# A change to a kernel

A Trainium2 kernel in raw Bass. Each change is traced through the code before it is run; then its result is given, and at the end why.

## The inputs

From the reference program:

~~~python
D_MODEL = 1024
BATCH = 1
SEQ = 2048
DEPTH = 1
CHUNK = 64
Q_BLOCK = 128
D_MIX = D_MODEL
D_ATTN = D_MIX // 2
D_RWKV = D_MIX - D_ATTN
DH_A = 64
DV_A = 2 * DH_A
H_A = D_ATTN // DV_A
ROT_DIM = DH_A // 4
ROPE_THETA = 500000.0
QK_NORM_EPS = 1e-6
SUBLN_EPS = 1e-5
RWKV_HEAD = 64
H_R = D_RWKV // RWKV_HEAD
DECAY_LORA = 64
AAA_LORA = 64
GATE_LORA = 128
LN_X_EPS = 64e-5
RWKV_COLS = 3 * D_RWKV + DECAY_LORA + AAA_LORA + GATE_LORA
D_IN = 3 * D_ATTN + RWKV_COLS
N_GROUPS = 4
EXPERTS_PER_GROUP = 8
N_EXPERTS = N_GROUPS * EXPERTS_PER_GROUP
TOP_K = 2
D_EXPERT = 512
MOE_BLOCK = 128
NORM_EPS = 1e-6
kernel_name = 'hymba_diffattn_rwkv7_hmoe_block'
_drawn_inputs = setup_inputs
def setup_inputs(seed: int = 0) -> dict:
    key = jax.random.key(seed)
    ks = iter(jax.random.split(key, 32))
    f32 = jnp.float32
    L = DEPTH
    nrm = lambda shape, sc: jax.random.normal(next(ks), shape, f32) * sc
    uni = lambda shape, lo, hi: jax.random.uniform(next(ks), shape, f32, lo, hi)
    return {
        'x': nrm((BATCH, SEQ, D_MODEL), 1.0),
        'ln1_g': 1.0 + nrm((L, D_MODEL), 0.02),
        'w_in': nrm((L, D_MODEL, D_IN), D_MODEL ** -0.5),
        'q_norm_g': 1.0 + nrm((L, DH_A), 0.02),
        'k_norm_g': 1.0 + nrm((L, DH_A), 0.02),
        'lambda_q1': nrm((L, DH_A), 0.1),
        'lambda_k1': nrm((L, DH_A), 0.1),
        'lambda_q2': nrm((L, DH_A), 0.1),
        'lambda_k2': nrm((L, DH_A), 0.1),
        'subln_g': 1.0 + nrm((L, DV_A), 0.02),
        'shift_mu': uni((L, RWKV_COLS), 0.0, 1.0),
        'w0': uni((L, D_RWKV), -6.5, -1.5),
        'w_lora_up': nrm((L, DECAY_LORA, D_RWKV), 0.1),
        'a0': nrm((L, D_RWKV), 0.1),
        'a_lora_up': nrm((L, AAA_LORA, D_RWKV), AAA_LORA ** -0.5),
        'g_lora_up': nrm((L, GATE_LORA, D_RWKV), GATE_LORA ** -0.5),
        'k_k': 0.85 + nrm((L, D_RWKV), 0.02),
        'k_a': 1.0 + nrm((L, D_RWKV), 0.02),
        'r_k': nrm((L, D_RWKV), 0.1),
        'ln_x_g': 1.0 + nrm((L, D_RWKV), 0.02),
        'ln_x_b': nrm((L, D_RWKV), 0.02),
        'w_out': nrm((L, D_MIX, D_MODEL), D_MIX ** -0.5),
        'ln2_g': 1.0 + nrm((L, D_MODEL), 0.02),
        'w_router_group': nrm((L, D_MODEL, N_GROUPS), D_MODEL ** -0.5),
        'b_router_group': nrm((L, N_GROUPS), 0.01),
        'w_router_expert': nrm((L, D_MODEL, N_EXPERTS), D_MODEL ** -0.5),
        'b_router_expert': nrm((L, N_EXPERTS), 0.01),
        'w_exp_gate': nrm((L, N_EXPERTS, D_MODEL, D_EXPERT), D_MODEL ** -0.5),
        'w_exp_up': nrm((L, N_EXPERTS, D_MODEL, D_EXPERT), D_MODEL ** -0.5),
        'w_exp_down': nrm((L, N_EXPERTS, D_EXPERT, D_MODEL), D_EXPERT ** -0.5),
    }
def setup_inputs(seed=0):
    import zlib
    import numpy as np
    out = dict(_drawn_inputs(seed))
    spreads = {}
    factors = {'k_norm_g': 8.992,
     'lambda_q1': 64.0,
     'w_lora_up': 2.739,
     'a0': 2.672,
     'k_k': 10.58,
     'k_a': 3.524,
     'ln_x_g': 9.498,
     'ln_x_b': 3.942,
     'b_router_group': 18.569,
     'b_router_expert': 13.527,
     'q_norm_g': 2.687,
     'lambda_k2': 3.045,
     'subln_g': 4.393,
     'ln2_g': 3.472}
    for name, (base, spread) in spreads.items():
        noise = np.random.default_rng([zlib.crc32(name.encode()), seed]).standard_normal(out[name].shape)
        drawn = base * np.exp(spread * noise) if base else spread * noise
        out[name] = __import__('jax').numpy.asarray(drawn.astype(out[name].dtype))
    for name, factor in factors.items():
        out[name] = (out[name] * factor).astype(out[name].dtype)
    return out
~~~

## The kernel

This version passes the check below. Parts that the changes do not touch are left out, as marked.

~~~python
from contextlib import ExitStack
import concourse.bass as bass
from concourse import mybir
import numpy as np
F32 = mybir.dt.float32
I32 = mybir.dt.int32
U32 = mybir.dt.uint32
ACT = mybir.ActivationFunctionType
ALU = mybir.AluOpType
AX = mybir.AxisListType.X
P = 128
D = 1024
S = 2048
KC = D // P
GT = 256
# ... lines 16 to 21 left out
NPAIR = 4
C = 64
NCH = S // C
CPG = GT // C
ROW = 5 * C + 1
# ... lines 27 to 40 left out
class Pool:
    def __init__(self, nc, ctx, tag):
        self.nc, self.ctx, self.tag = nc, ctx, tag
    def sb(self, name, shape, dt=F32):
        return self.ctx.enter_context(self.nc.sbuf_tensor(f"{self.tag}_{name}", shape, dt))
    def ps(self, name, shape, dt=F32):
        return self.ctx.enter_context(self.nc.psum_tensor(f"{self.tag}_{name}", shape, dt))
# ... lines 48 to 51 left out
        self.sem, self.turn, self.per, self.n = sem, turn, per, 0
# ... lines 53 to 62 left out
def wide(ap, n):
    return ap.unsqueeze(2).broadcast_to([ap.shape[0], ap.shape[1], n])
def middle(ap, n):
    return ap.unsqueeze(1).broadcast_to([ap.shape[0], n, ap.shape[1]])
MAIN = [("mix", 12), ("mix", 13)]
for _p in range(NPAIR):
# ... lines 69 to 74 left out
for _p in range(NPAIR):
# ... lines 76 to 88 left out
def project(nc, io, dr):
    with ExitStack() as ctx:
# ... lines 91 to 128 left out
        tp = m.ps("tp", [P, KC, P])
        big = [m.ps(f"big{i}", [P, 512]) for i in range(2)]
        aux_a = [m.ps(f"aux_a{i}", [P, 512]) for i in range(2)]
        aux_d = [m.ps(f"aux_d{i}", [P, 512]) for i in range(2)]
# ... lines 133 to 159 left out
        s_apart = m.sem("apart")
# ... lines 161 to 165 left out
        s_dve = m.sem("dve")
# ... lines 167 to 182 left out
        def _(sp):
# ... lines 184 to 200 left out
            with sp.Fori(0, NG) as g:
                sp.wait_ge(s_qo, 8 * g + 1)
                sp.dma_start(cosin[:, :, :], io["c_cosin"][:, :, bass.ds(g * GT, GT)]).then_inc(s_cs, 16)
                for j, (kind, i) in enumerate(MAIN):
                    if j in X_TURN:
                        t = X_TURN[j]
                        sp.wait_ge(s_tp, XT * (g + 1) + t + 1)
                        sp.dma_start(xt[:, t, :], io["x"][bass.ds(g * GT + 2 * GT + t * P, P), :]).then_inc(s_x[t], 16)
                    for what, p in AUX_A[j]:
                        if what == "g":
                            sp.wait_ge(s_aa_free, NA * g + ORDER_A.index((what, p)) + 3)
                            sp.dma_start(dr["g"][p, :, bass.ds(g * GT, GT)], gout[:, :]).then_inc(o_g, 16)
                        if what == "kk":
                            sp.wait_ge(s_prep, 4 * g + p + 2)
                            sp.dma_start(dr["chunks"][bass.ds(g * CPG, CPG), :, p, :].rearrange("c p n -> p c n"),
                                         st[:, :, :]).then_inc(o_st, 16)
                    for what, p in AUX_D[j]:
                        if what == "bonus":
                            sp.wait_ge(s_ad_free, ND * g + ORDER_D.index((what, p)) + 3)
                            sp.dma_start(dr["bonus"][p, :, bass.ds(g * GT, GT)], bon[:, :]).then_inc(o_bon, 16)
                    for p in TURNS[j]:
                        sp.wait_ge(s_qo, 8 * g + p + 2)
                        sp.dma_start(dr["qk"][p, :, bass.ds(g * GT, GT)], qo[:, :]).then_inc(o_q, 16)
                    if kind == "v":
                        sp.wait_ge(s_evac, NM * g + j + 3)
                        sp.dma_start(dr["v"][bass.ds(g * GT + i * P, P), :], vo[:, :]).then_inc(o_v, 16)
# ... lines 227 to 239 left out
        def _(pe):
            pe.wait_ge(s_first, 32)
            pe.wait_ge(s_ncol, 1)
            pe.sem_inc(s_main, 1)
# ... lines 244 to 301 left out
        def _(act):
            act.sem_inc(s_evac, 2)
            act.sem_inc(s_aa_free, 2)
            act.sem_inc(o_g, 16)
            act.sem_inc(o_v, 16)
# ... lines 307 to 376 left out
        def _(dve):
            for sem, n in ((s_xnT, 1), (s_mixed, 2), (s_prep, 1), (s_qn, 2), (s_qo, 1), (s_ad_free, 2),
                           (o_st, 16), (o_bon, 16), (o_q, 16)):
                dve.sem_inc(sem, n)
# ... lines 381 to 395 left out
            def group(g, half):
                ch = Count(s_dve, g, 2 * RT - 14 + 4 * 7 + 8 * 3)
# ... lines 398 to 400 left out
                for j, (kind, i) in enumerate(MAIN):
# ... lines 402 to 455 left out
                    for p in TURNS[j]:
# ... lines 457 to 460 left out
                        dve.sem_inc(s_apart, 1)
# ... lines 462 to 495 left out
def width(u):
# ... lines 497 to 523 left out
def attend(nc, io, dr, keep):
    with ExitStack() as ctx:
# ... lines 526 to 539 left out
        sums = m.sb("sums", [P, RE, 2, 4])
# ... lines 541 to 543 left out
        sc = [m.ps(f"sc{n}", [P, 2, SEG]) for n in range(2)]
        ptp = [m.ps(f"ptp{n}", [P, SEG]) for n in range(2)]
        op = [m.ps(f"op{n}", [P, 512]) for n in range(2)]
# ... lines 547 to 563 left out
        s_dve = m.sem("dve")
        block = ctx.enter_context(nc.Block())
        STEPS = attention_steps()
        def after(eng, sem, n):
            if n > 0:
                eng.wait_ge(sem, n)
        @block.sync
        def _(sp):
            def load(h):
                x = h % 2
                after(sp, s_sc, NU_H * (h - 1))
                sp.dma_start(qT[x][:, :], dr["qk"][h]).then_inc(s_ld[x], 16)
                sp.dma_start(kT[x][:, :], dr["qk"][h + H_A]).then_inc(s_ld[x], 16)
                after(sp, s_pv, NU_H * (h - 1))
# ... lines 578 to 585 left out
        def _(pe):
            pe.wait_ge(s_const, 48)
            for kind, u in STEPS:
                if kind == "scores":
                    t, s = UNITS[u]
                    h, i, w = t // NT, t % NT, width(u)
                    if u == first_unit(h * NT):
                        pe.wait_ge(s_ld[h % 2], 32 * (h // 2) + 32)
                    after(pe, s_exp, u - 1)
                    halves = [slice(64 * c, 64 * c + 64) for c in range(2)]
                    diag = s == i // 4
                    for c, rows in enumerate(halves):
                        ins = pe.matmul(sc[u % 2][:, c, 0:w], qT[h % 2][rows, i * P:(i + 1) * P],
                                        kT[h % 2][rows, s * SEG:s * SEG + w], start=True, stop=not diag)
                    if diag:
                        for c, rows in enumerate(halves):
                            ins = pe.matmul(sc[u % 2][:, c, w - C:w], mask[rows, 0, :], mask[rows, 1, C:],
                                            start=False, stop=True)
                    ins.then_inc(s_sc, 1)
                if kind == "turn":
                    pe.wait_ge(s_pd, u + 1)
                    after(pe, s_pt, u - 1)
                    for b in range(width(u) // P):
# ... lines 609 to 611 left out
                if kind == "values":
# ... lines 613 to 617 left out
                    if s == 0:
                        after(pe, s_o, t - 1)
                    for b in range(width(u) // P):
# ... lines 621 to 625 left out
        def _(act):
            act.wait_ge(s_lam, 3)
            act.activation(lam[:, 2:4], lam[:, 0:2], ACT.Exp).then_inc(s_lam, 1)
            for kind, u in STEPS:
                if kind == "soft":
                    (t, s), w = UNITS[u], width(u)
                    act.wait_ge(s_mx, u + 1)
                    after(act, s_pd, u + 1 - RE)
# ... lines 634 to 642 left out
                if kind == "turn":
                    w = width(u)
                    act.wait_ge(s_tr, u + 1)
                    after(act, s_pv, u - 1)
                    act.activation(pt[:, u % 2, 0:w], ptp[u % 2][:, 0:w], ACT.Copy).then_inc(s_pt, 1)
        @block.gpsimd
        def _(pool):
            for kind, u in STEPS:
                if kind == "scale":
                    (t, s), w = UNITS[u], width(u)
                    pool.wait_ge(s_cf, t + 1)
                    after(pool, s_pd, u - 1)
# ... lines 655 to 657 left out
        def _(dve):
            dve.wait_ge(s_const, 48)
            pairs = lams[:, :, :].rearrange("p (a b) n -> p a b n", b=2)
            dve.tensor_tensor(pairs[:, :, 0, :], pairs[:, :, 0, :], pairs[:, :, 1, :], ALU.mult).then_inc(s_lam, 2)
            dve.wait_ge(s_lam, 2)
            dve.tensor_reduce(lam[:, 0:2], pairs[:, :, 0, :], AX, ALU.add).then_inc(s_lam, 1)
# ... lines 664 to 669 left out
            ch = Count(s_dve, 0, 5 * NT * H_A)
            for kind, u in STEPS:
                if kind == "soft":
                    (t, s), w = UNITS[u], width(u)
# ... lines 674 to 683 left out
                    dve.tensor_tensor(f[:, r, :, 0:n], wide(nm, n), nmx[:, r, :, 0:n], ALU.subtract).then_inc(s_df, 1)
                if kind == "stats":
                    dve.wait_ge(s_f, t + 1)
                    link(dve, ch, dve.tensor_tensor(cf[:, r, :, 0:n], f[:, r, :, 0:n], sums[:, r, :, 0:n], ALU.mult))
                    link(dve, ch, dve.tensor_reduce(den, cf[:, r, :, 0:n], AX, ALU.add))
                    link(dve, ch, dve.reciprocal(rd, den))
                    link(dve, ch, dve.tensor_tensor(rs, rd, sign[:, :], ALU.mult))
                    dve.tensor_tensor(cf[:, r, :, 0:n], f[:, r, :, 0:n], wide(rs, n), ALU.mult).then_inc(s_cf, 1)
                    dve.wait_ge(s_cf, t + 1)
                if kind == "combine":
                    (t, s), w = UNITS[u], width(u)
                    dve.wait_ge(s_t, u + 1)
                    after(dve, s_tr, u - 3)
                    dve.scalar_tensor_tensor(pd[:, u % 4, 0:w], e[:, u % RE, 0, 0:w],
                                             cf[:, t % RE, 0, s:s + 1], tt[:, u % 2, 0:w], ALU.mult, ALU.add)\
                        .then_inc(s_pd, 1)
                if kind == "out":
                    t = u
                    dve.wait_ge(s_pv, last_unit(t) + 1)
                    h, i = t // NT, t % NT
                    dve.tensor_copy(keep["o"][:, i, h * P:(h + 1) * P], op[t % 2][:, 0:P]).then_inc(s_o, 1)
            ch.end("attend, VectorE")
SERIAL = ("s1", "s2", "s3", "y1", "y2", "y3")
PE_ORDER = ("gl", "gb", "s1", "r1", "s2", "r2", "tok", "r3", "s3", "r4", "y1", "r5", "y2", "r6", "y3", "r7", "gk", "r8")
ACT_ORDER = ("s1", "r1", "s2", "r2", "tok", "r3", "r5", "y3", "r7")
DVE_ORDER = ("gl", "gb", "r2", "r3", "r4", "s3", "r6", "gk", "r8")
class Pieces:
    def __init__(self, sem, order, c, has_pre=True, has_serial=True):
        self.sem = sem
        self.base = sum(n not in SERIAL for n in order) + len(order) * c if has_serial else 0
        self.names = [n for n in order if (has_pre or n in SERIAL) and (has_serial or n not in SERIAL)]
    def before(self):
        return self.base
    def after(self, name):
        return self.base + (self.names.index(name) + 1)
def recur(nc, io, dr, keep, ahead):
    with ExitStack() as ctx:
        m = Pool(nc, ctx, "rw")
        raw = m.sb("raw", [P, 2, NPAIR, ROW])
        cin = [m.sb(f"cin{x}", [P, NPAIR, ROW]) for x in range(2)]
        eye = m.sb("eye", [P, C])
        mgb = m.sb("mgb", [P, 2 * C])
        mgk = m.sb("mgk", [P, 2 * C])
        mgl = m.sb("mgl", [P, 3, C])
        gb = [m.sb(f"gb{x}", [P, NPAIR, 2 * C]) for x in range(2)]
        gk = [m.sb(f"gk{x}", [P, NPAIR, 2 * C]) for x in range(2)]
        gl = m.sb("gl", [P, NPAIR, 3, C])
        w = m.sb("w", [P, NPAIR, 3, C])
# ... lines 732 to 738 stand in the diff
        sa0 = m.sb("sa0", [P, NPAIR, C])
        sa = m.sb("sa", [P, NPAIR, C])
# ... lines 741 to 747 stand in the diff
        s_pe = m.sem("pe")
        s_act = m.sem("act")
        s_dve = m.sem("dve")
        s_init = m.sem("init")
        s_dchain = m.sem("dchain")
        s_masked = m.sem("masked")
        s_apart, s_apart2 = m.sem("apart"), m.sem("apart2")
# ... lines 755 to 763 stand in the diff
                             (mgl[:, :, :], io["c_mgl"])):
                sp.dma_start(dst, src).then_inc(s_const, 16)
            for x in range(2):
                sp.dma_start(raw[:, x], dr["chunks"][x]).then_inc(s_ld[x], 16)
            ahead(sp)
            for i in range(TURNS):
                for x in range(2):
                    sp.wait_ge(s_cin, 2 * i + x + 1)
                    sp.dma_start(raw[:, x], dr["chunks"][2 * i + x + 2]).then_inc(s_ld[x], 16)
        @block.gpsimd
        def _(pool):
            for x in range(2):
                pool.wait_ge(s_ld[x], 16)
                pool.tensor_copy(cin[x][:, :, :], raw[:, x]).then_inc(s_cin, 1)
            for i in range(TURNS):
                for x in range(2):
                    pool.wait_ge(s_ld[x], 16 * i + 32)
                    pool.wait_ge(s_pe, Pieces(s_pe, PE_ORDER, 2 * i + x).after("y1"))
                    pool.wait_ge(s_dve, Pieces(s_dve, DVE_ORDER, 2 * i + x).after("s3"))
# ... lines 783 to 864 stand in the diff
            for c in range(NCH - 1):
                half(c, c % 2)
            half(NCH - 1, 1, has_pre=False)
        @block.scalar
        def _(act):
# ... lines 870 to 895 stand in the diff
            half(NCH - 1, 1, has_pre=False)
        @block.vector
        def _(dve):
            def half(c, x, has_pre=True, has_serial=True):
# ... lines 900 to 905 stand in the diff
                        dve.tensor_copy(lu4[:, 1], pairs(bank)[:, :, C:2 * C])
                        src = pairs(bank)[:, :, 0:C]
                    else:
                        src = quarter(bank)
# ... lines 910 to 935 stand in the diff
            for c in range(NCH - 1):
                half(c, c % 2)
            half(NCH - 1, 1, has_pre=False)
NEG = -1e30
class Early:
    def __init__(self, nc, io, dr, keep, ctx):
        m = Pool(nc, ctx, "me")
        self.dr, self.blank = dr, io["c_blank"]
        self.before = m.sb("before", [P, P])
        self.ones = m.sb("ones", [P, P])
        self.caps = m.sb("caps", [P, 2, NE])
        self.bnum = m.sb("bnum", [P, 2])
        self.w_out = keep["w_out"]
        self.w_rt = m.sb("w_rt", [P, KC, 4 + NE])
        self.b_rt = m.sb("b_rt", [P, 4 + NE])
        self.cols = keep["cols"]
        self.subln = m.sb("subln", [P, P])
        self.ident = keep["ident"]
# ... lines 954 to 956 left out
        self.bg = m.sb("bg", [P, 2, 2, NPAIR, GT])
        self.s_const, self.s_wout, self.s_blank = m.sem("const"), m.sem("wout"), m.sem("blank")
        self.s_bg = [m.sem(f"bg_ld{x}") for x in range(2)]
        self.consts = [(self.w_rt[:, :, :], io["w_rt"]),
# ... lines 961 to 963 left out
                       (self.before[:, :], io["c_before"]), (self.ones[:, :], io["c_ones"]),
# ... lines 965 to 992 left out
def merge(nc, io, dr, keep, early, weights):
    with ExitStack() as ctx:
# ... lines 995 to 999 left out
        before, ones, caps, bnum = early.before, early.ones, early.caps, early.bnum
# ... lines 1001 to 1008 left out
        mix = m.sb("mix", [P, 2, 2 * NPAIR, GT])
# ... lines 1010 to 1042 left out
        pm = m.ps("pm", [P, 2, 512])
        pt = m.ps("pt", [P, 512])
        pr = m.ps("pr", [P, 512])
        po = m.ps("po", [P, 2, 512])
        ph = m.ps("ph", [P, KC, P])
# ... lines 1048 to 1060 left out
        s_apart = m.sem("apart")
# ... lines 1062 to 1083 left out
        def _(sp):
            def load_x(i, x):
                cols_g = bass.ds((2 * i + x) * GT, GT)
                sp.dma_start(xin[:, x], io["x"][cols_g, :].rearrange("(t p) n -> p t n", p=P)).then_inc(s_x[x], 16)
            def turn(i, x, prep, mean, main, late):
# ... lines 1089 to 1091 left out
                if T == NG - 1:
                    sp.wait_ge(s_mix, NG)
                    sp.wait_ge(s_oT, 2 * NG)
                    weights.gate_up(sp, bass.ds(0, 1), 0)
                    for q in range(2):
                        weights.down(sp, bass.ds(EPG * q, 1), q)
# ... lines 1098 to 1100 left out
                for t in range(XT):
                    rows = bass.ds(T * GT + t * P, P)
                    sp.wait_ge(s_h, 2 * T + t + 2)
                    sp.dma_start(io["out"][0, rows, :], hb[:, t, :]).then_inc(o_h[t], 16)
# ... lines 1105 to 1107 left out
                    sp.dma_start(dr["hn"][rows, :], hn[:, t, :]).then_inc(o_hn[t], 16)
                if T == NG - 1:
                    sp.wait_ge(s_proj, 2 * NG)
                    weights.gate_up(sp, bass.ds(EPG, 1), 1)
# ... lines 1112 to 1118 left out
        def _(pool):
# ... lines 1120 to 1124 left out
            for tile in range(NT):
                pool.wait_ge(s_place, tile + 1)
                for n in range(2):
                    pool.indirect_dma_start(dr["table"], bass.IndirectOffsetOnAxis(slot[:, tile, n:n + 1], 0),
# ... lines 1129 to 1132 left out
            for n in range(2):
                pool.indirect_dma_start(keep["tb"][:, n, :, :].rearrange("p t w -> p (t w)"), None, seats,
                                        bass.IndirectOffsetOnAxis(keep["seat"][:, n:n + 1], 0)).then_inc(keep["s_tb"][n], 16)
        @block.tensor
        def _(pe):
            def project_tile(i, x, t, between=None):
                T = 2 * i + x
                tok = slice(t * P, (t + 1) * P)
# ... lines 1141 to 1144 left out
                for n in range(2):
                    for k in range(KC):
# ... lines 1147 to 1150 left out
                        ins = pe.matmul(po[:, n, :], mix[:, x, k, tok], w_out[:, k, 512 * n:512 * n + 512],
# ... lines 1152 to 1158 left out
            def rank(tile):
# ... lines 1160 to 1164 left out
                pe.matmul(out, before[:, :], picked[:, tile % 2, :], start=True, stop=False)
# ... lines 1166 to 1276 left out
        def _(dve):
# ... lines 1278 to 1301 left out
            def choose(tile):
                link(dve.tensor_copy(g8[:, 0:4], lg[:, 0:4]))
                dve.sem_inc(s_apart, 1)
                link(dve.max(m8[:, :], g8[:, :]))
                dve.sem_inc(s_apart, 1)
# ... lines 1307 to 1310 left out
                dve.sem_inc(s_apart, 1)
                link(dve.max(v8[:, :], pen[:, :]))
                dve.tensor_scalar(sm[:, 2:3], v8[:, 0:1], -1.0, None, ALU.mult).then_inc(s_v8, 1)
                dve.sem_inc(s_apart, 1)
# ... lines 1315 to 1331 left out
            def place(tile):
                link(dve.tensor_tensor(dest[:, :], ranks(tile), caps[:, 0, :], ALU.add))
                link(dve.tensor_tensor(tmp[:, :, :], hot[:, tile % 2, :, :], middle(dest[:, :], 2), ALU.mult))
                link(dve.tensor_reduce(slotf[:, :], tmp[:, :, :], AX, ALU.add))
                dve.tensor_copy(slot[:, tile, :], slotf[:, :]).then_inc(s_place, 1)
            def list_blocks():
# ... lines 1338 to 1342 left out
                dve.tensor_tensor(past[:, :, :], middle(starts[:, :], 2), wide(bnum[:, :], NE), ALU.is_le)
                dve.tensor_tensor(left[:, :, :], middle(ends[:, :], 2), wide(bnum[:, :], NE), ALU.is_gt)
                link(dve.tensor_tensor(tmp[:, 0, :], caps[:, 1, :], starts[:, :], ALU.subtract))
                link(dve.tensor_tensor(past[:, :, :], past[:, :, :], left[:, :, :], ALU.mult))
                link(dve.tensor_tensor(left[:, :, :], middle(tmp[:, 0, :], 2), wide(bnum[:, :], NE), ALU.add))
# ... lines 1348 to 1359 left out
            def turn(i, x, prep, mean, main, late):
# ... lines 1361 to 1364 left out
                if prep:
# ... lines 1366 to 1373 left out
                    for t in range(XT):
# ... lines 1375 to 1378 left out
                        dve.scalar_tensor_tensor(o3, o3, 1.0 - LAMBDA_INIT, middle(subln[:, :], H_A), ALU.mult, ALU.mult)\
# ... lines 1380 to 1411 left out
                if prep:
                    for p in range(NPAIR):
# ... lines 1414 to 1418 left out
                    dve.tensor_tensor(mix[:, z, NPAIR:, :], yf, bg[:, z, 1], ALU.mult).then_inc(s_mix, 1)
                if main:
                    invert_sd(2 * T + 1, 1)
            for t in range(XT):
                dve.sem_inc(o_h[t], 16)
                dve.sem_inc(o_hn[t], 16)
            dve.sem_inc(s_h, 1)
            dve.sem_inc(s_gmax, 1)
# ... lines 1427 to 1436 left out
def experts(nc, io, dr, keep, weights):
    with ExitStack() as ctx:
# ... lines 1439 to 1446 left out
        rows = m.sb("rows", [P, 2 * P], U32)
# ... lines 1448 to 1459 left out
        px = m.ps("px", [P, 4, P])
        pgu = m.ps("pgu", [P, 2, HE])
        phT = m.ps("phT", [P, 512])
        py = m.ps("py", [P, 512])
        ptab = m.ps("ptab", [P, 2, 2, 512])
# ... lines 1465 to 1484 left out
        s_apart = m.sem("apart")
        s_apart_pe = m.sem("apart_pe")
        block = ctx.enter_context(nc.Block())
        def pairs(eng):
            return eng.value_load(keep["turns"][0:1, 0:1], min_val=NE - 1, max_val=NB // 2 - 1)
        def blocks_of(eng, v):
            n = eng.value_load(keep["blocks"][0:1, 0, bass.ds(v, 1)], min_val=2, max_val=S // BT + 1)
            first = eng.value_load(keep["blocks"][0:1, 1, bass.ds(v, 1)], min_val=0, max_val=NB - 2)
# ... lines 1493 to 1496 left out
        def _(sp):
            def refill(i, q):
                n, first = blocks_of(sp, 4 * i + q - 2)
                sp.wait_ge(s_pgu, first + n)
                weights.gate_up(sp, bass.ds(EPG * q + i, 1), q % 2)
                sp.wait_ge(s_py, first + n)
                weights.down(sp, bass.ds(EPG * q + i, 1), q % 2)
# ... lines 1504 to 1512 left out
        def _(pool):
            def gather_x():
                pool.indirect_dma_start(xb[:, :], None, hn2, bass.IndirectOffsetOnAxis(idx[:, 0:1], 0),
                                        bounds_check=LAST, oob_is_err=False).then_inc(s_x, 16)
            def next_x(b):
                pool.wait_ge(s_x, 16 * b + 16)
                pool.sem_inc(s_apart, 1)
                pool.tensor_copy(idx[:, :], rows[:, bass.ds(b + 2, 1)]).then_inc(s_idx, 1)
                pool.wait_ge(s_idx, b + 1)
                pool.sem_inc(s_apart, 1)
                pool.wait_ge(s_px, b + 2)
                pool.sem_inc(s_apart, 1)
                gather_x()
            def rows_acc(b, x):
                pool.tensor_copy(ida[:, :], rows[:, bass.ds(b, 1)]).then_inc(s_ida, 1)
                pool.wait_ge(s_ida, b + 1)
                pool.sem_inc(s_apart, 1)
                pool.indirect_dma_start(acc[x][:, :], None, out2, bass.IndirectOffsetOnAxis(ida[:, 0:1], 0),
                                        bounds_check=LAST, oob_is_err=False).then_inc(s_acc[x], 16)
            def scatter(b, x):
                pool.wait_ge(o_y, 16 * b + 32)
                pool.sem_inc(s_apart, 1)
                pool.tensor_copy(idy[:, :], rows[:, bass.ds(b, 1)]).then_inc(s_idy, 1)
                pool.wait_ge(s_idy, b + 1)
                pool.sem_inc(s_apart, 1)
                pool.wait_ge(s_yb, b + 2)
                pool.sem_inc(s_apart, 1)
                pool.indirect_dma_start(out2, bass.IndirectOffsetOnAxis(idy[:, 0:1], 0), yb[x][:, :], None,
# ... lines 1541 to 1545 left out
            for b, (to, sem) in enumerate(((xf, s_xf), (xb, s_x))):
                pool.indirect_dma_start(to[:, :], None, hn2, bass.IndirectOffsetOnAxis(rows[:, b:b + 1], 0),
# ... lines 1548 to 1554 left out
            more = pairs(pool)
            with pool.Fori(0, more) as i:
                for x in range(2):
# ... lines 1558 to 1561 left out
                    pool.sem_inc(s_apart, 1)
# ... lines 1563 to 1567 left out
            pool.sem_inc(s_apart, 1)
        @block.tensor
        def _(pe):
# ... lines 1571 to 1598 left out
            def body(b, x, before, i, y):
                transpose_h(before)
# ... lines 1601 to 1604 left out
                down(before, i, y)
# ... lines 1606 to 1608 left out
            def turn(i, x, n, first):
                pe.wait_ge(s_wi[1 - x], 32 * (i + x) + 32)
                pe.sem_inc(s_apart_pe, 1)
# ... lines 1612 to 1639 left out
        def _(act):
# ... lines 1641 to 1646 left out
            for n in range(2):
                act.wait_ge(s_tb[n], 16)
                act.activation(tg[:, n], middle(tb[:, n, :, 1], PARTS), ACT.Copy).then_inc(s_tg, 1)
# ... lines 1650 to 1652 left out
            act.sem_inc(s_hT, 1)
            silu(0)
            more = pairs(act)
# ... lines 1656 to 1664 left out
        def _(dve):
            gain = cols[:, PC_LN2:PC_LN2 + KC].rearrange("p (h k) -> p k h", h=2)
            def copy_x():
                dve.tensor_tensor(xT[:, :, :].rearrange("p k (h t) -> p k h t", t=BT),
                                  px[:, :, :].rearrange("p k (h t) -> p k h t", t=BT),
                                  gain.unsqueeze(3).broadcast_to([P, 4, 2, BT]), ALU.mult).then_inc(s_xT, 1)
# ... lines 1671 to 1675 left out
            def add(b, x, turn):
                dve.wait_ge(s_py, b + 1)
                dve.wait_ge(s_acc[x], 16 * turn + 16)
                dve.wait_ge(o_y, 16 * b + 16)
                dve.scalar_tensor_tensor(yb[x][:, :], py[:, :], gates[:, bass.ds(b, 1)], acc[x][:, :],
                                         ALU.mult, ALU.add).then_inc(s_yb, 1)
# ... lines 1682 to 1685 left out
            dve.sem_inc(s_yb, 1)
# ... lines 1687 to 1691 left out
            for n in range(2):
                dve.wait_ge(s_pte, n + 1)
                dve.tensor_copy(rows[:, n * P:(n + 1) * P], ptab[:, n, 0, 0:P]).then_inc(s_rows, 1)
# ... lines 1695 to 1698 left out
            more = pairs(dve)
# ... lines 1700 to 1706 left out
def build(nc, io, out):
    def scratch(name, shape, dt=F32):
        return nc.dram_tensor(name, shape, dt).ap()
    dr = {
        "qk": scratch("qk_s", [8, P, S]), "v": scratch("v_s", [S, DA]),
        "chunks": scratch("chunks_s", [NCH, P, NPAIR, ROW]),
        "hn": scratch("hn_s", [S, D]), "table": scratch("table_s", [TABLE, 2]), "spare": scratch("spare_s", [2, P, 1]),
        "bonus": scratch("bonus_s", [NPAIR, P, S]), "g": scratch("g_s", [NPAIR, P, S]),
# ... lines 1715 to 1740 left out
def constants():
# ... lines 1742 to 1751 left out
    ones2 = np.kron(np.eye(2), np.ones((64, 64))).astype(np.float32)
# ... lines 1753 to 1755 left out
    row, col = np.arange(P)[:, None] % C, np.arange(C)[None, :]
    one = lambda a: a.astype(np.float32)
    past = one(row <= col)
    mgb = np.concatenate([one((row < col) & (row // 16 == col // 16)), past], 1)
    mgk = np.concatenate([one(row < col), past], 1)
# ... lines 1761 to 1764 left out
    return {"c_ident": np.eye(P, dtype=np.float32), "c_ones2": ones2, "c_cosin": cosin,
            "c_reset": reset, "c_mean2": ones2 / 64,
            "c_giota": np.ascontiguousarray(np.broadcast_to(np.arange(NE, dtype=np.float32) // EPG, (P, NE))),
            "c_eiota": np.ascontiguousarray(np.broadcast_to(np.arange(NE, dtype=np.float32).reshape(NE // EPG, EPG).T.reshape(-1), (P, NE))),
            "c_before": np.triu(np.ones((P, P), np.float32), 1), "c_ones": np.ones((P, P), np.float32),
            "c_caps": np.ascontiguousarray(np.broadcast_to(np.stack(
# ... lines 1771 to 1774 left out
            "c_eye": one(row == col), "c_mgb": mgb, "c_mgk": mgk, "c_mgl": mgl}
def kernel(**inputs):
# ... lines 1777 to 1789 left out
    both = np.concatenate([np.asarray(inputs["w_router_group"])[0], np.asarray(inputs["w_router_expert"])[0]], 1)
    arrays["w_rt"] = np.ascontiguousarray(both.reshape(KC, P, 4 + NE).transpose(1, 0, 2))
    both = np.concatenate([np.asarray(inputs["b_router_group"])[0], np.asarray(inputs["b_router_expert"])[0]])
    arrays["b_rt"] = np.ascontiguousarray(np.broadcast_to(both, (P, 4 + NE)))
    arrays["subln"] = np.ascontiguousarray(np.broadcast_to(np.asarray(inputs["subln_g"])[0], (P, P)))
    lams = np.stack([np.asarray(inputs[n])[0] for n in ("lambda_q1", "lambda_k1", "lambda_q2", "lambda_k2")])
    arrays["lams"] = np.ascontiguousarray(np.broadcast_to(lams, (P, 4, 64)))
# ... lines 1797 to 1804 left out
~~~

## The check

Each version is built for the chip and then run in the instruction-level simulator with its race detector on. The run must end, and the outputs must be finite and agree with the reference within bounds. A version can fail by a data race, a semaphore race, a deadlock, NaN or inf, wrong values, a read of memory that it has not written, or a refusal by the build. The simulator fills memory that was never written with NaN and refuses most reads of bytes that still belong to an earlier tile.

## Change 1, to the kernel above

~~~diff
--- before.py
+++ after.py
@@ -732,7 +732,7 @@
         lu4 = m.sb("lu4", [P, 2, NPAIR, C])
         l8 = m.sb("l8", [P, NPAIR, C])
         q = [m.sb(f"q{n}", [P, NPAIR, C]) for n in range(4)]
-        ty = m.sb("ty", [P, 2, 2, NPAIR, C])
+        ty = m.sb("ty", [P, 2, NPAIR, 2, C])
         q5 = [m.sb(f"q5{x}", [P, NPAIR, C]) for x in range(2)]
         tbk = [m.sb(f"tbk{x}", [P, NPAIR, 2, C]) for x in range(2)]
         tv = [m.sb(f"tv{x}", [P, NPAIR, C]) for x in range(2)]
@@ -741,7 +741,7 @@
         ds_ = m.sb("ds", [P, NPAIR, C])
         state = m.sb("state", [P, NPAIR, C])
         y = keep["y"]
-        ps = [m.ps(f"ps{n}", [P, 512]) for n in range(8)]
+        ps = [m.ps(f"ps{n}", [P, NPAIR, 4 * C]) for n in range(4)]
         s_const = m.sem("const")
         s_ld = [m.sem(f"ld{x}") for x in range(2)]
         s_cin = m.sem("cin_done")
@@ -755,9 +755,12 @@
         block = ctx.enter_context(nc.Block())
         TURNS = NCH // 2 - 1
         def quarter(n, k=0):
-            return ps[n][:, 256 * k:256 * k + 256].rearrange("p (a n) -> p a n", n=C)
-        def pairs(n, width=2 * C):
-            return ps[n][:, :].rearrange("p (a n) -> p a n", n=width)
+            return ps[n][:, :, k * C:(k + 1) * C]
+        def pairs(n):
+            return ps[n][:, :, 0:2 * C]
+        def turned(c, has_serial):
+            n = c + 1 if has_serial else 0
+            return (1, 2) if n % 2 == 0 else (2, 1)
         @block.sync
         def _(sp):
             for dst, src in ((eye[:, :], io["c_eye"]), (mgb[:, :], io["c_mgb"]), (mgk[:, :], io["c_mgk"]),
@@ -783,82 +786,96 @@
                     pool.sem_inc(s_apart2, 1)
                     pool.tensor_copy(cin[x][:, :, :], raw[:, x]).then_inc(s_cin, 1)
         HALVES = [slice(0, C), slice(C, P)]
+        def token_half(p, r):
+            return HALVES[r] if p < NPAIR // 2 else HALVES[1 - r]
         @block.tensor
         def _(pe):
             def half(c, x, has_pre=True, has_serial=True):
                 a = Pieces(s_act, ACT_ORDER, c, has_pre, has_serial)
                 d = Pieces(s_dve, DVE_ORDER, c, has_pre, has_serial)
                 nx = 1 - x if has_serial else x
+                F, G, H, W = 0, *turned(c, has_serial), 3
                 def product(out, lhs, rhs, start=True, stop=True):
                     return pe.matmul(out, lhs, rhs, start=start, stop=stop)
                 def every(*products, parted=True):
                     if parted:
                         pe.sem_inc(s_apart, 1)
-                    for p in range(NPAIR):
+                    for j in range(NPAIR // 2):
                         for f in products:
-                            for rows in HALVES:
-                                ins = f(p, rows)
+                            for p in (j, j + NPAIR // 2):
+                                for r in range(2):
+                                    ins = f(p, HALVES[r], token_half(p, r))
                     ins.then_inc(s_pe, 1)
                 A, R, B, K, V = (slice(n * C, (n + 1) * C) for n in range(5))
                 AR = slice(0, 2 * C)
                 U = slice(0, C)
                 if has_pre:
                     pe.wait_ge(s_cin, c + 2 if has_serial else 1)
-                    every(lambda p, r: product(quarter(1)[r, p, :], cin[nx][r, p, A], cin[nx][r, p, B]))
-                    every(lambda p, r: product(pairs(0)[r, p, :], cin[nx][r, p, B], cin[nx][r, p, AR]), parted=False)
+                    every(lambda p, r, t: product(quarter(F)[t, p, :], cin[nx][r, p, A], cin[nx][r, p, B]))
+                    every(lambda p, r, t: product(pairs(G)[t, p, :], cin[nx][r, p, B], cin[nx][r, p, AR]), parted=False)
                 if has_serial:
                     pe.wait_ge(s_dve, d.before())
                     pe.wait_ge(s_act, a.before())
-                    every(lambda p, r: product(quarter(2)[r, p, :], cin[x][r, p, A], state[r, p, :], stop=False),
-                          lambda p, r: product(quarter(2)[r, p, :], gk[x][r, p, 0:C], tv[x][r, p, :], start=False))
+                    pe.sem_inc(s_apart, 1)
+                    for j in range(NPAIR // 2):
+                        for p in (j, j + NPAIR // 2):
+                            for r in range(2):
+                                product(quarter(H)[token_half(p, r), p, :], cin[x][HALVES[r], p, A], state[HALVES[r], p, :],
+                                        start=j == 0, stop=False)
+                    for p in range(NPAIR):
+                        for t in HALVES:
+                            ins = product(quarter(H)[t, p, :], gk[x][t, p, 0:C], tv[x][t, p, :],
+                                          start=False, stop=p % 2 == 1)
+                    ins.then_inc(s_pe, 1)
                 if has_pre:
                     pe.wait_ge(s_dve, d.after("gb"))
-                    every(lambda p, r: product(pairs(3)[r, p, 0:C], gl[r, p, 0, :], gb[nx][r, p, U]),
-                          lambda p, r: product(pairs(3)[r, p, C:2 * C], gb[nx][r, p, U], gl[r, p, 0, :]))
+                    every(lambda p, r, t: product(quarter(W, 0)[t, p, :], gl[t, p, 0, :], gb[nx][t, p, U]),
+                          lambda p, r, t: product(quarter(W, 1)[t, p, :], gb[nx][t, p, U], gl[t, p, 0, :]))
                 if has_serial:
                     pe.wait_ge(s_act, a.after("s1"))
-                    every(lambda p, r: product(quarter(4)[r, p, :], q5[x][r, p, :], sa0[r, p, :]))
+                    every(lambda p, r, t: product(quarter(F)[t, p, :], q5[x][t, p, :], sa0[t, p, :]))
                 if has_pre:
                     pe.wait_ge(s_act, a.after("r1"))
-                    every(lambda p, r: product(pairs(5)[r, p, :], w[r, p, 2, :], w[r, p, 0:2, :].rearrange("p a n -> p (a n)")),
-                          lambda p, r: product(quarter(6)[r, p, :], w[r, p, 1, :], w[r, p, 2, :]))
-                    every(lambda p, r: product(pairs(7)[r, p, 0:C], cin[nx][r, p, B], eye[r, :]),
-                          lambda p, r: product(pairs(7)[r, p, C:2 * C], cin[nx][r, p, K], eye[r, :]),
-                          lambda p, r: product(quarter(1)[r, p, :], cin[nx][r, p, V], eye[r, :]), parted=False)
+                    every(lambda p, r, t: product(pairs(G)[t, p, :], w[t, p, 2, :], w[t, p, 0:2, :].rearrange("p a n -> p (a n)")),
+                          lambda p, r, t: product(quarter(H)[t, p, :], w[t, p, 1, :], w[t, p, 2, :]))
+                    every(lambda p, r, t: product(quarter(W, 0)[t, p, :], cin[nx][r, p, B], eye[r, :]),
+                          lambda p, r, t: product(quarter(W, 1)[t, p, :], cin[nx][r, p, K], eye[r, :]),
+                          lambda p, r, t: product(quarter(W, 2)[t, p, :], cin[nx][r, p, V], eye[r, :]), parted=False)
                     pe.wait_ge(s_act, a.after("r2"))
                     pe.wait_ge(s_dve, d.after("r2"))
-                    every(lambda p, r: product(quarter(0)[r, p, :], lu4[r, 0, p, :], q[0][r, p, :]),
-                          lambda p, r: product(quarter(2)[r, p, :], lu4[r, 1, p, :], lu4[r, 0, p, :]))
+                    every(lambda p, r, t: product(quarter(F)[t, p, :], lu4[t, 0, p, :], q[0][t, p, :]),
+                          lambda p, r, t: product(quarter(H)[t, p, :], lu4[t, 1, p, :], lu4[t, 0, p, :]))
                 if has_serial:
                     pe.wait_ge(s_act, a.after("s2"))
-                    every(lambda p, r: product(quarter(3)[r, p, :], tbk[x][r, p, 0, :], sa[r, p, :], stop=False),
-                          lambda p, r: product(quarter(3)[r, p, :], tbk[x][r, p, 1, :], tv[x][r, p, :], start=False))
+                    every(lambda p, r, t: product(quarter(G)[r, p, :], tbk[x][t, p, 0, :], sa[t, p, :], stop=False),
+                          lambda p, r, t: product(quarter(G)[r, p, :], tbk[x][t, p, 1, :], tv[x][t, p, :], start=False))
                 if has_pre:
                     pe.wait_ge(s_act, a.after("r3"))
                     pe.wait_ge(s_dve, d.after("r3"))
-                    every(lambda p, r: product(quarter(4)[r, p, :], l8[r, p, :], q[1][r, p, :]))
+                    every(lambda p, r, t: product(quarter(W)[t, p, :], l8[t, p, :], q[1][t, p, :]))
                 if has_serial:
-                    every(lambda p, r: product(quarter(5)[r, p, :], state[r, p, :], cin[x][r, p, R], p == 0, False), parted=False)
+                    every(lambda p, r, t: product(quarter(H)[r, p, :], state[r, p, :], cin[x][r, p, R],
+                                                  p % (NPAIR // 2) == 0, False), parted=False)
                 if has_pre:
                     pe.wait_ge(s_dve, d.after("r4"))
-                    every(lambda p, r: product(quarter(6, 0)[r, p, :], q[2][r, p, :], eye[r, :]),
-                          lambda p, r: product(quarter(6, 1)[r, p, :], gl[r, p, 1, :], q[2][r, p, :]))
+                    every(lambda p, r, t: product(quarter(F, 0)[t, p, :], q[2][t, p, :], eye[t, :]),
+                          lambda p, r, t: product(quarter(F, 1)[t, p, :], gl[t, p, 1, :], q[2][t, p, :]))
                 if has_serial:
-                    every(lambda p, r: product(quarter(5)[r, p, :], tv[x][r, p, :], gk[x][r, p, C:2 * C], False, False),
+                    every(lambda p, r, t: product(quarter(H)[r, p, :], tv[x][t, p, :], gk[x][t, p, C:2 * C], False, False),
                           parted=False)
                 if has_pre:
                     pe.wait_ge(s_act, a.after("r5"))
-                    every(lambda p, r: product(quarter(0)[r, p, :], ty[r, 0, 0, p, :], ty[r, 0, 1, p, :]))
+                    every(lambda p, r, t: product(quarter(W)[t, p, :], ty[t, 0, p, 0, :], ty[t, 0, p, 1, :]))
                 if has_serial:
-                    every(lambda p, r: product(quarter(5)[r, p, :], sa[r, p, :], gb[x][r, p, C:2 * C], False, p == NPAIR - 1),
-                          parted=False)
+                    every(lambda p, r, t: product(quarter(H)[r, p, :], sa[t, p, :], gb[x][t, p, C:2 * C], False,
+                                                  p % (NPAIR // 2) == 1), parted=False)
                 if has_pre:
                     pe.wait_ge(s_dve, d.after("r6"))
-                    every(lambda p, r: product(quarter(7, 0)[r, p, :], q[3][r, p, :], eye[r, :]),
-                          lambda p, r: product(quarter(7, 1)[r, p, :], gl[r, p, 2, :], q[3][r, p, :]))
-                    every(lambda p, r: product(pairs(2)[r, p, :], cin[nx][r, p, K], cin[nx][r, p, AR]), parted=False)
+                    every(lambda p, r, t: product(quarter(F, 0)[t, p, :], q[3][t, p, :], eye[t, :]),
+                          lambda p, r, t: product(quarter(F, 1)[t, p, :], gl[t, p, 2, :], q[3][t, p, :]))
+                    every(lambda p, r, t: product(pairs(G)[t, p, :], cin[nx][r, p, K], cin[nx][r, p, AR]), parted=False)
                     pe.wait_ge(s_act, a.after("r7"))
-                    every(lambda p, r: product(quarter(4)[r, p, :], ty[r, 1, 0, p, :], ty[r, 1, 1, p, :]))
+                    every(lambda p, r, t: product(quarter(W)[t, p, :], ty[t, 1, p, 0, :], ty[t, 1, p, 1, :]))
             pe.wait_ge(s_const, 64)
             pe.wait_ge(s_init, 1)
             half(0, 0, has_serial=False)
@@ -870,26 +887,27 @@
             def half(c, x, has_pre=True, has_serial=True):
                 t = Pieces(s_pe, PE_ORDER, c, has_pre, has_serial)
                 nx = 1 - x if has_serial else x
+                F, G, H, W = 0, *turned(c, has_serial), 3
                 def piece(name, *copies):
                     act.wait_ge(s_pe, t.after(name))
                     for dst, src in copies:
                         ins = act.activation(dst, src, ACT.Copy)
                     ins.then_inc(s_act, 1)
                 if has_serial:
-                    piece("s1", (sa0[:, :, :], quarter(2)))
+                    piece("s1", (sa0[:, :, :], quarter(H)))
                 if has_pre:
-                    piece("r1", (w[:, :, 1:3, :].rearrange("p a b n -> p a (b n)"), pairs(3)))
+                    piece("r1", (w[:, :, 1:3, :].rearrange("p a b n -> p a (b n)"), pairs(W)))
                 if has_serial:
-                    piece("s2", (sa[:, :, :], quarter(4)))
+                    piece("s2", (sa[:, :, :], quarter(F)))
                 if has_pre:
-                    piece("r2", (lu4[:, 0], quarter(6)))
-                    piece("tok", (tbk[nx][:, :, :, :].rearrange("p a b n -> p a (b n)"), pairs(7)), (tv[nx][:, :, :], quarter(1)))
-                    piece("r3", (l8[:, :, :], quarter(2)))
-                    piece("r5", (ty[:, 0].rearrange("p a b n -> p (a b n)"), ps[6][:, :]))
+                    piece("r2", (lu4[:, 0], quarter(H)))
+                    piece("tok", (tbk[nx][:, :, :, :].rearrange("p a b n -> p a (b n)"), pairs(W)), (tv[nx][:, :, :], quarter(W, 2)))
+                    piece("r3", (l8[:, :, :], quarter(H)))
+                    piece("r5", (ty[:, 0].rearrange("p a b n -> p a (b n)"), pairs(F)))
                 if has_serial:
-                    piece("y3", (y[:, :, bass.ds(c * C, C)], quarter(5)))
+                    piece("y3", (y[:, :, bass.ds(c * C, C)], quarter(H)))
                 if has_pre:
-                    piece("r7", (ty[:, 1].rearrange("p a b n -> p (a b n)"), ps[7][:, :]))
+                    piece("r7", (ty[:, 1].rearrange("p a b n -> p a (b n)"), pairs(F)))
             half(0, 0, has_serial=False)
             for c in range(NCH - 1):
                 half(c, c % 2)
@@ -900,6 +918,7 @@
                 t = Pieces(s_pe, PE_ORDER, c, has_pre, has_serial)
                 d = Pieces(s_dve, DVE_ORDER, c, has_pre, has_serial)
                 nx = 1 - x if has_serial else x
+                F, G, H, W = 0, *turned(c, has_serial), 3
                 def add(name, bank, old, new):
                     dve.wait_ge(s_pe, t.after(name))
                     if name == "r2":
@@ -910,26 +929,26 @@
                     dve.tensor_tensor(new[:, :, :], src, old, ALU.add).then_inc(s_dve, 1)
                 if has_pre:
                     dve.wait_ge(s_pe, t.after("gl"))
-                    dve.tensor_tensor(gl[:, :, :, :], quarter(1).unsqueeze(2).broadcast_to([P, NPAIR, 3, C]),
+                    dve.tensor_tensor(gl[:, :, :, :], quarter(F).unsqueeze(2).broadcast_to([P, NPAIR, 3, C]),
                                       mgl[:, :, :].unsqueeze(1).broadcast_to([P, NPAIR, 3, C]), ALU.mult).then_inc(s_dve, 1)
                     dve.wait_ge(s_pe, t.after("gb"))
-                    dve.tensor_tensor(gb[nx][:, :, :], pairs(0), middle(mgb[:, :], NPAIR), ALU.mult).then_inc(s_masked, 1)
+                    dve.tensor_tensor(gb[nx][:, :, :], pairs(G), middle(mgb[:, :], NPAIR), ALU.mult).then_inc(s_masked, 1)
                     dve.wait_ge(s_masked, c + 2 if has_serial else 1)
                     dve.tensor_tensor(w[:, :, 0, :], gb[nx][:, :, 0:C], middle(eye[:, :], NPAIR), ALU.add).then_inc(s_dve, 1)
-                    add("r2", 5, w[:, :, 0, :], q[0])
-                    add("r3", 0, q[0][:, :, :], q[1])
-                    add("r4", 4, q[1][:, :, :], q[2])
+                    add("r2", G, w[:, :, 0, :], q[0])
+                    add("r3", F, q[0][:, :, :], q[1])
+                    add("r4", W, q[1][:, :, :], q[2])
                 if has_serial:
                     dve.wait_ge(s_pe, t.after("y1"))
-                    dve.tensor_tensor(ds_[:, :, :], quarter(3), state[:, :, :], ALU.add).then_inc(s_dchain, 1)
+                    dve.tensor_tensor(ds_[:, :, :], quarter(G), state[:, :, :], ALU.add).then_inc(s_dchain, 1)
                     dve.wait_ge(s_dchain, c + 1)
                     dve.tensor_tensor(state[:, :, :], ds_[:, :, :], cin[x][:, :, 5 * C:5 * C + 1].broadcast_to([P, NPAIR, C]),
                                       ALU.mult).then_inc(s_dve, 1)
                 if has_pre:
-                    add("r6", 0, q[2][:, :, :], q[3])
+                    add("r6", W, q[2][:, :, :], q[3])
                     dve.wait_ge(s_pe, t.after("gk"))
-                    dve.tensor_tensor(gk[nx][:, :, :], pairs(2), middle(mgk[:, :], NPAIR), ALU.mult).then_inc(s_dve, 1)
-                    add("r8", 4, q[3][:, :, :], q5[nx])
+                    dve.tensor_tensor(gk[nx][:, :, :], pairs(G), middle(mgk[:, :], NPAIR), ALU.mult).then_inc(s_dve, 1)
+                    add("r8", W, q[3][:, :, :], q5[nx])
             dve.memset(state[:, :, :], 0.0).then_inc(s_init, 1)
             dve.wait_ge(s_const, 64)
             half(0, 0, has_serial=False)
~~~

### Trace

1. The diff, hunk by hunk.
 - `ty` becomes `[P, 2, NPAIR, 2, C]`; the byte count is the same.
 - `ps` becomes four tensors `[P, NPAIR, 4 * C]` where there were eight `[P, 512]`.
 - `quarter` and `pairs` index columns per pair, and `turned` is added to swap tensors 1 and 2 from half to half.
 - PE: `token_half` is added, `every` gets a new order and a third argument, and `s1` is written out as two loops. Every product gets new banks F, G, H, W.
 - ACT and DVE: the sources are renamed to F, G, H, W. Semaphores and the order lists are unchanged.

2. Space and banks. One tensor is 4*256*4 = 4096 bytes per partition, two 2 KiB banks. Four take 16384 bytes, all of PSUM, as eight single banks did. Pairs 0 and 1 lie in the first bank of a tensor, pairs 2 and 3 in the second. A `quarter` output is 64 columns and a `pairs` output 128, so no matmul crosses a bank. The ACT and DVE reads stride over two banks, which the Trainium skill, "Advanced Engine Details and Errata", allows in one instruction.

3. Shapes. `pairs(F)` is [P,4,128]. `ty[:, 0]` rearranged to `p a (b n)` is [P,4,128]. The `w` and `tbk` destinations are [P,4,128] too. `quarter(W, 2)` into `tv` is [P,4,64]. `gl` reads `quarter(F)` broadcast to [P,4,3,64]. In `add("r2", ...)` both halves of `pairs(bank)` are [P,4,64]. `pairs` lost its `width`, and no printed call passes one.

4. Does the swapped half keep operands together? For p=2, r=0, t is partitions 64-127.
 - `gl`: `cin[nx][r]` on both sides, output at t. `gb` and `gk` do the same; `tok` takes `cin[nx][r]` with `eye[r]` to t.
 - r1 to r8 use `gl`, `gb`, `w`, `q`, `lu4`, `l8`, `ty` all at t, with `eye[t]`. The masks repeat modulo C, so either half serves.
 - `s1`: `cin[x][r]` with `state[r]` to t, then `gk[x][t]` with `tv[x][t]` to t.
 - `s3`: `tbk[t]` with `sa[t]` to r, where `ds_` adds `state`.
 - y1: `state[r]`, `cin[r]` to r. y2 and y3: `tv[t]`, `gk[t]` and `sa[t]`, `gb[t]` to r, where `y` is laid out.
 Both operands of every product start on the same partition, and each reader finds its head. Row 0 to column 64 is a 64x64 tile of the array, so the new placement is legal.

5. Accumulation bits. In `s1`, j=0 runs p=0 and p=2 with `start=True`, one per bank on each output half, which clears that bank's bits there. j=1 runs p=1 and p=3 with `start=False`; their columns are clear and are overwritten. The second loop adds, with `stop` on p=1 and p=3, the last in each bank. y1 starts at `p % 2 == 0`, which `every` visits first as (0, 2); y3 stops at p=1 and p=3. Does another `start=True` hit H between y1 and y3? Between them come r5 (F) and r6 (W) only. `s3` in G opens and closes p=0 and p=2 before p=1 and p=3 start; data survive a bit clear, as the Trainium skill's PSUM page says.

6. Reuse of F in a middle half, c=5.
 - gl writes F; DVE reads it. `s2` writes F after `d.after("gb")`.
 - r3 writes F after `a.after("r2")`, which lies behind ACT's `s2` read.
 - r5 writes after `d.after("r4")`, behind DVE's r3 read.
 - r7 writes after `d.after("r6")`; ACT's r5 read was waited for before r6.
 - The next gl follows r8, which waited `a.after("r7")`.

7. Reuse of W. r1 is read by ACT, and tok follows `a.after("r1")`. r4 follows `a.after("r3")`, behind `tok` in `ACT_ORDER`. r6 comes after the `d.after("r4")` wait, and r8 after `d.after("r6")`. The next r1 waits for the next `gb`, behind DVE's r8.

8. Reuse of G and H, with the swap. The first half has n=0: G=1, H=2. c=0 has n=1: G=2, H=1. c=1 has n=2: G=1, H=2. c=31 has n=32: G=1, H=2.
 Suspicion: the next half's `gb` writes G, the former H, which ACT may still be reading for `y3`, and only `s_cin` is waited for there. The line `pe.wait_ge(s_act, a.after("r7"))` before r8 closes this, since `y3` precedes `r7` in `ACT_ORDER` and both signal `s_act`. The new H is the former G, last read by DVE's `gk`; `pe.wait_ge(s_dve, d.before())` precedes `s1`.
 Inside a half: r2 writes G after `a.after("r1")`, which follows DVE's gb product through r1's own `d.after("gb")`. `s3` writes G after `d.after("r2")`, and gk after `d.after("r6")`, behind DVE's `s3`. In H, r2 follows ACT's `s1`, r3 follows `a.after("r2")`, y1 follows `a.after("r3")`.
 For c=31 without pre: `s2` and `s3` rest on `a.before()` and `d.before()`, and y1 on `a.after("s1")`.

9. Bank collisions between engines. The order of step 8 holds per whole tensor, so no two engines meet in one bank. DVE and ACT overlap only on different tensors: r2 is G against H, r3 F against H, the tail W and G against F and H.

10. Two row tiles on one bank and quadrant. In one `every` the four tiles are (row 0, column 0, bank 0), (row 1, column 64, bank 0), (row 0, column 64, bank 1), (row 1, column 0, bank 1): distinct bank and quadrant pairs. Later products of an `every` keep the same row for the same bank and half.
 The mapping changes with no wait in two places. In `s1`, p=3 r=1 writes the second bank's lower half from row 1; the other loop reaches that half from row 0 at p=2, behind p=0 and p=1 on row 0. Each of these occupies row 0 in turn, so p=2 begins about two matmuls after p=3 began.
 In the last half y2 follows y1 directly: p=3 r=0 from row 0, then p=2 r=0 from row 1, behind y1's p=3 r=1 and y2's p=0 r=1 on row 1. The distance is again two matmuls, and the Trainium skill has matmuls start and end in program order. With pre, r5 stands between as well. This closes by spacing, less firmly than by a wait.

11. Counts and waits. `s1` increments `s_pe` once, on its last product, as `every` does; its `s_apart` increment is kept. The orders `PE_ORDER`, `ACT_ORDER`, `DVE_ORDER` match the calls, and no wait moved across another. Hence no new cycle.

12. Weighing. Addressing, bits, reuse and shapes all close. The riskiest new access is `gb` into the former H, closed by `pe.wait_ge(s_act, a.after("r7"))`; what remains open is the row-tile change at `s1` and at y1 to y2, which spacing covers. The forecast is that the version passes, with a small chance that the detector objects to those row tiles.

Verdict before the run: it passes the check (chance of passing: 85 in 100).

### Result

The version failed with a data race.

~~~text
PsumBankConflict: PSUM bank conflict (core 0): PE WRITE(rw_ps1) and the earlier PE WRITE(rw_ps1) both use PSUM bank 3, partitions 0-31, and nothing orders them: the earlier instruction is PE instruction #3616 and engine PE is only synchronized with PE instructions through #3592. PSUM collision: two Tensor Engine matmuls from different row tiles (stationary operands at SBUF partitions 64 and 0, tiling mode 64x64) write the same PSUM bank quadrant (partitions 0-63 and 0-63) without ordering. The PE array runs different row tiles of one tiling mode concurrently; on trn2 this is NRT error 1004 (PSUM_COLLISION) at 4 or more fp32 columns per matmul and silently wrong sums at 1-2 columns.
Prior Instruction I-9115 :  PE Matmult out=[dt.float32@rw_ps1_set+768:[[1024, 64], [1, 64]]] in=[dt.float32@rw_state_set+16576:[[256, 64], [1, 64]], dt.float32@rw_cin0_set+83139:[[1284, 64], [1, 64]]] start_tensor_calc=False stop_tensor_calc=False tile_size=(64, 64) tile_position=(64, 0) 
Current Instruction I-9120 :  PE Matmult out=[dt.float32@rw_ps1_set+512:[[1024, 64], [1, 64]]] in=[dt.float32@rw_tv0_set+128:[[256, 64], [1, 64]], dt.float32@rw_gk0_set+256:[[512, 64], [1, 64]]] start_tensor_calc=False stop_tensor_calc=False tile_size=(64, 64) tile_position=(0, 0) 
~~~

## Trying a fix

Step 10 found both unwaited row-tile changes but let spacing cover them. I-9115 is `s1`'s p=3 from partition 64; I-9120 is p=2 from 0. PE #3616 is synchronized only through #3592. Both changes need completion waits, y1 to y2 in every half: `d.after("r4")` covers only what precedes y1.

~~~diff
--- before.py
+++ after.py
@@ -753,4 +753,5 @@
         s_masked = m.sem("masked")
         s_apart, s_apart2 = m.sem("apart"), m.sem("apart2")
+        s_rowturn = m.sem("rowturn")
         block = ctx.enter_context(nc.Block())
         TURNS = NCH // 2 - 1
@@ -821,6 +822,9 @@
                         for p in (j, j + NPAIR // 2):
                             for r in range(2):
-                                product(quarter(H)[token_half(p, r), p, :], cin[x][HALVES[r], p, A], state[HALVES[r], p, :],
-                                        start=j == 0, stop=False)
+                                ins = product(quarter(H)[token_half(p, r), p, :], cin[x][HALVES[r], p, A],
+                                              state[HALVES[r], p, :], start=j == 0, stop=False)
+                    ins.then_inc(s_rowturn, 1)
+                    pe.wait_ge(s_rowturn, c + 1)
+                    pe.sem_inc(s_apart, 1)
                     for p in range(NPAIR):
                         for t in HALVES:
@@ -862,6 +866,6 @@
                           lambda p, r, t: product(quarter(F, 1)[t, p, :], gl[t, p, 1, :], q[2][t, p, :]))
                 if has_serial:
-                    every(lambda p, r, t: product(quarter(H)[r, p, :], tv[x][t, p, :], gk[x][t, p, C:2 * C], False, False),
-                          parted=False)
+                    pe.wait_ge(s_pe, Pieces(s_pe, PE_ORDER, c, has_pre, has_serial).after("y1"))
+                    every(lambda p, r, t: product(quarter(H)[r, p, :], tv[x][t, p, :], gk[x][t, p, C:2 * C], False, False))
                 if has_pre:
                     pe.wait_ge(s_act, a.after("r5"))
~~~

The new semaphore completes `s1`'s state products before the token products; its count is c + 1, one per serial half. The y2 wait uses the count y1 already raises, so `PE_ORDER` stands. Both waits look back on PE, so no cycle arises. Other row changes in F, G and W already follow waits through ACT or DVE. The remaining risks are the semaphore total, the added `s_apart` increments and a fault hidden so far, which seem small. Chance of passing: 88 in 100.

The patched version passed the check.

The run confirms that the two waits together pass the check; the patched version was not run on a chip. Neither was tested alone, so the y1 to y2 wait is not proven necessary. The patch cures: completion now precedes each row-tile change. It gives up overlap between `s1`'s loops, even for pairs 0 and 1, which keep their rows. "PE #3616 is synchronized only through #3592" is misread: #3616 is the earlier write, and engine PE is synchronized through #3592.

## Why change 1 failed

The PSUM page and the message state the rule: different row tiles of one tiling mode may not write one quadrant of one PSUM bank at once, and software must synchronise them. `sem_inc(s_apart, 1)` is no wait. Before the change, operand and output rows in `recur` were always the same half, so the row tile per quadrant never changed. On a chip an actual overlap is an error or wrong data; whether the intervening matmuls suffice is not run.

The trace in hindsight. Step 10 closed the pair "by spacing", as if issue distance and "matmuls start and end in program order" counted as ordering. Its count of two matmuls in `s1` takes only those on row 0; four stand between.

Its second place, y1 to y2, is also unordered by the code, though no run reported it. "With pre, r5 stands between as well" gives no order: PE waits there only for `d.after("r4")`, and DVE does `r4` before the piece that waits for `y1`. The patched version waits for the count of `y1` itself.

Step 10's list of four tiles is also too general. It holds for products that cross halves, such as `gl` or `s3`, while r1 to r8, `s2` and y1 write the second bank from (row 0, column 0) and (row 1, column 64); the bank and quadrant pairs stay distinct all the same. Step 12's forecast carried the spacing error over.

To carry over. When a change lets one PSUM bank quadrant be written from different row tiles of one tiling mode, look, wherever the row tile changes, for an explicit drain of PE or for a PE wait that counts an increment attached to the earlier write or to a later matmul, or one that another engine raised after it had itself waited for such an increment; a few intervening matmuls or a bare `sem_inc` do not order them.
